# A change to a kernel

A Trainium2 kernel in Tile. Each change is traced through the code before it is run; then its result is given, and at the end why.

## The inputs

From the reference program:

~~~python
D_MODEL = 1024
BATCH = 1
SEQ = 256
DEPTH = 2
CHUNK = 64
N_MIXERS = 2
N_CONV_LAYERS = (DEPTH + 1) // 2
N_MLA_LAYERS = DEPTH // 2
D_FF = 2816
FFN_RES_WEIGHT = 0.5
CONV_WIDTH = 31
N_HEADS = 8
QK_NOPE = 128
QK_ROPE = 64
V_HEAD = 128
Q_LORA = 512
KV_LORA = 256
ROPE_THETA = 10000.0
Q_BLOCK = 128
RMS_EPS = 1e-6
POS_OFFSET_MAX = 65536
kernel_name = "hybrid_conformer_conv_mla_macaron"
_drawn_inputs = setup_inputs
def setup_inputs(seed: int = 0) -> dict:
    key = jax.random.key(seed)
    ks = jax.random.split(key, 24)
    f32 = jnp.float32
    def w(k, shape, fan_in):
        return jax.random.normal(k, shape, f32) * (fan_in ** -0.5)
    def gain(k, shape):
        return 1.0 + 0.02 * jax.random.normal(k, shape, f32)
    x = jax.random.normal(ks[0], (BATCH, SEQ, D_MODEL), f32)
    offset = jax.random.randint(ks[1], (BATCH, 1), 0, POS_OFFSET_MAX, dtype=jnp.int32)
    positions = offset + jnp.arange(SEQ, dtype=jnp.int32)[None, :]
    return {
        "x": x,
        "positions": positions,
        "ffn_norm1": gain(ks[2], (DEPTH, D_MODEL)),
        "ffn1_w1": w(ks[3], (DEPTH, D_MODEL, D_FF), D_MODEL),
        "ffn1_w3": w(ks[4], (DEPTH, D_MODEL, D_FF), D_MODEL),
        "ffn1_w2": w(ks[5], (DEPTH, D_FF, D_MODEL), D_FF),
        "mix_norm": gain(ks[6], (DEPTH, D_MODEL)),
        "ffn_norm2": gain(ks[7], (DEPTH, D_MODEL)),
        "ffn2_w1": w(ks[8], (DEPTH, D_MODEL, D_FF), D_MODEL),
        "ffn2_w3": w(ks[9], (DEPTH, D_MODEL, D_FF), D_MODEL),
        "ffn2_w2": w(ks[10], (DEPTH, D_FF, D_MODEL), D_FF),
        "conv_w_pw1": w(ks[11], (N_CONV_LAYERS, D_MODEL, 2 * D_MODEL), D_MODEL),
        "conv_w_dw": w(ks[12], (N_CONV_LAYERS, CONV_WIDTH, D_MODEL), CONV_WIDTH),
        "conv_norm": gain(ks[13], (N_CONV_LAYERS, D_MODEL)),
        "conv_w_pw2": w(ks[14], (N_CONV_LAYERS, D_MODEL, D_MODEL), D_MODEL),
        "mla_w_a": w(ks[15], (N_MLA_LAYERS, D_MODEL, Q_LORA + KV_LORA + QK_ROPE), D_MODEL),
        "mla_q_norm": gain(ks[16], (N_MLA_LAYERS, Q_LORA)),
        "mla_kv_norm": gain(ks[17], (N_MLA_LAYERS, KV_LORA)),
        "mla_w_uq": w(ks[18], (N_MLA_LAYERS, Q_LORA, N_HEADS, QK_NOPE + QK_ROPE), Q_LORA),
        "mla_w_ukv": w(ks[19], (N_MLA_LAYERS, KV_LORA, N_HEADS, QK_NOPE + V_HEAD), KV_LORA),
        "mla_w_o": w(ks[20], (N_MLA_LAYERS, N_HEADS * V_HEAD, D_MODEL), N_HEADS * V_HEAD),
        "final_norm": gain(ks[21], (D_MODEL,)),
    }
def setup_inputs(seed=0):
    import zlib
    import numpy as np
    out = dict(_drawn_inputs(seed))
    spreads = {}
    factors = {'ffn_norm1': 4.755,
     'mix_norm': 4.206,
     'ffn_norm2': 5.764,
     'conv_norm': 3.963,
     'mla_q_norm': 8.0,
     'mla_kv_norm': 8.0,
     'final_norm': 2.762}
    for name, (base, spread) in spreads.items():
        noise = np.random.default_rng([zlib.crc32(name.encode()), seed]).standard_normal(out[name].shape)
        drawn = base * np.exp(spread * noise) if base else spread * noise
        out[name] = __import__('jax').numpy.asarray(drawn.astype(out[name].dtype))
    for name, factor in factors.items():
        out[name] = (out[name] * factor).astype(out[name].dtype)
    return out
~~~

## The kernel

This version passes the check below. Parts that the changes do not touch are left out, as marked.

~~~python
import math
from contextlib import ExitStack
import numpy as np
import concourse.bass as bass
import concourse.tile as tile
from concourse import mybir
from concourse.masks import make_identity
from concourse._compat import with_exitstack
F32 = mybir.dt.float32
F32R = mybir.dt.float32r
BF16 = mybir.dt.bfloat16
I32 = mybir.dt.int32
AF = mybir.ActivationFunctionType
ALU = mybir.AluOpType
AX = mybir.AxisListType
P = 128
D = 1024
S = 256
NT = S // P
KT = D // P
DFF = 2816
NF = DFF // P
HB = 2048
CHUNK = 64
TAPS = 31
PAD = TAPS - 1
H = 8
NOPE = 128
ROPE = 64
VH = 128
QL = 512
KVL = 256
THETA = 10000.0
EPS = 1e-6
RAW_BUFS = 4
W_BUFS = 4
WARM = 23
PIECES = 2
BEHIND = 6
FAST = (0, 2, 4, 6, 8)
CONV_DVE = ((0, 0, 22, 0), (0, 0, 31, 1), (2, 0, 31, 2), (3, 22, 31, 2), (5, 0, 31, 2), (7, 0, 25, None))
CONV_POOL = ((0, 22, 31, 0), (1, 0, 31, 0), (1, 0, 31, 1), (3, 0, 22, 2), (6, 0, 25, None))
CONV_PE = ((6, 25, 31), (7, 25, 31))
CONV_FIRST = (0, 1)
CONV_LAST = (6, 7)
CONV_QUAD = 4
PH = 4
QO = 9
QT = S // PH
CONV_ORDER = (0, 2, 1, 3, 4, 5, 6, 7)
CONV_PLAIN = 4
SCALE = float((NOPE + ROPE) ** -0.5)
GCOL = {}
# ... lines 54 to 58 left out
NG = _n
def _parts(x, n, bits):
    out = []
    for _ in range(n):
        e = math.frexp(x)[1] - bits
        p = math.floor(x * 2.0 ** -e) * 2.0 ** e
        out.append(p)
        x -= p
    return out + [x]
@with_exitstack
def trunk(ctx: ExitStack, tc: tile.TileContext, x, xt, pos, invf, gains, gfin, wdw, wq,
          f1w13, f1w2, f2w13, f2w2, cw1, cw2, wa, wuq, wukv, wo, out):
    nc = tc.nc
    const = ctx.enter_context(tc.tile_pool(name="const", bufs=1))
    rawp = ctx.enter_context(tc.tile_pool(name="raw", bufs=RAW_BUFS))
    wp = ctx.enter_context(tc.tile_pool(name="w", bufs=W_BUFS))
    xp = ctx.enter_context(tc.tile_pool(name="x", bufs=1))
    tmp = ctx.enter_context(tc.tile_pool(name="tmp", bufs=2))
    small = ctx.enter_context(tc.tile_pool(name="small", bufs=4))
    dram = ctx.enter_context(tc.tile_pool(name="dram", bufs=1, space=bass.MemoryType.DRAM))
    ps = ctx.enter_context(tc.tile_pool(name="ps", bufs=1, space=bass.MemoryType.PSUM))
    n_uid = [0]
    def uid(s):
        n_uid[0] += 1
        return f"{s}_{n_uid[0]}"
    BANKS = {"A": 4, "B": 3, "C": 1}
    def bank(tag, name):
        return ps.tile([P, 512], F32, tag=tag, name=uid(name), bufs=BANKS[tag])
# ... lines 87 to 108 left out
    def order(ins, first):
        tc.add_manual_dep(ins.ins, first.name, mybir.DependencyInfo(
            mybir.DependencyClass.NoSync, mybir.DependencyReason.DATA), reason="order")
    def behind(ins):
        for first in ahead_of.get(ins.ins.engine, [])[-BEHIND:]:
            order(ins, first)
    def load(src, pieces=1):
        if isinstance(src, tuple) and src[0] == "fast":
            return load_fast(src[1])
        if isinstance(src, tuple):
            raw = rawp.tile([P, HB], F32, tag="raw", name=uid("raw"))
# ... lines 120 to 122 left out
        raw = rawp.tile([P, HB], F32, tag="raw", name=uid("raw"))
        hi = wp.tile([P, HB], F32R, tag="hi", name=uid("hi"))
        lo = wp.tile([P, HB], F32R, tag="lo", name=uid("lo"))
# ... lines 126 to 134 left out
    def load_fast(src):
        raw = rawp.tile([P, HB], F32, tag="raw", name=uid("raw"))
        sums = rawp.tile([P, HB], F32, tag="raw", name=uid("sums"))
# ... lines 138 to 144 left out
        for x, cols in ((raw, ((0, 512), (1024, 2048))), (sums, ((0, 1024), (1024, 2048)))):
            hi = wp.tile([P, HB], F32R, tag="hi", name=uid("hi"))
            lo = wp.tile([P, HB], F32R, tag="lo", name=uid("lo"))
# ... lines 148 to 152 left out
    def urgent(f):
        def g(*args, **kw):
            traced = nc.cur_bb.bb.instructions
            n = len(traced)
            with tc.high_priority():
                r = f(*args, **kw)
            last = {ins.engine: ins for ins in traced[n:]}
            for engine, ins in last.items():
                ahead_of.setdefault(engine, []).append(ins)
            return r
        return g
    def slots(b):
        return 2 if isinstance(blocks[b], tuple) and blocks[b][0] == "fast" else 1
    def load_ahead(ahead=W_BUFS - 2):
        b = n_used[0]
        while b < len(blocks) and slots(b) <= ahead:
            ahead -= slots(b)
            b += 1
        load_to(b)
    def load_to(last):
        while len(loaded) < last:
            loaded.append(load(blocks[len(loaded)], PIECES))
    def weights(n=1, more=True, ahead=W_BUFS - 2):
        out = []
        for _ in range(n):
            n_used[0] += 1
            if more:
                load_ahead(ahead)
            else:
                load_ahead(0)
            out.append(loaded[n_used[0] - 1])
        return out
    G = const.tile([P, NG], F32, name="G")
    h = [const.tile([P, D], F32, name=f"h{tb}") for tb in range(NT)]
    nc.scalar.dma_start(G, gains)
    xraw = rawp.tile([P, HB], F32, tag="raw", name="xraw")
    xk = xraw.rearrange("p (k t) -> p k t", t=S)
    nc.scalar.dma_start(xk[:, 1:2], xt[:, 1:2])
    first_raw = [rawp.tile([P, HB], F32, tag="raw", name=uid("raw")) for _ in range(2)]
    first_dma = []
    def fetch(to, src):
        dma = nc.sync.dma_start(to, src)
        if first_dma:
            order(dma, first_dma[-1].ins)
        first_dma.append(dma)
# ... lines 198 to 205 left out
    ident = const.tile([P, P], F32, name="ident")
    make_identity(nc, ident)
    neghalf = const.tile([P, 1], F32, name="neghalf")
    nc.gpsimd.memset(neghalf, -0.5)
    nc.scalar.activation(const.tile([P, 1], F32, name="silu"), neghalf, AF.Silu)
    still = const.tile([P, 256], BF16, name="still")
    nc.vector.memset(still, 0.0)
    def keep_warm(n, tag="C", after=None):
        b = bank(tag, "warm")
        for _ in range(n):
            mm = nc.tensor.matmul(b[:, :256], still[:, :P], still, start=True, stop=True)
            if after is not None:
                order(mm, after.ins)
    keep_warm(WARM)
    def mm3(o, ah, al, bh, bl, start, stop, after=()):
        mm = nc.tensor.matmul(o, ah, bl, start=start, stop=False)
        for a in after:
            order(mm, a.ins)
        nc.tensor.matmul(o, ah, bh, start=False, stop=False)
        return nc.tensor.matmul(o, al, bh, start=False, stop=stop)
    def some(o, kinds, ah, al, bh, bl, start, stop):
        for n, kind in enumerate(kinds):
            mm = nc.tensor.matmul(o, al if kind == "x" else ah, bl if kind == "l" else bh,
                                  start=start and n == 0, stop=stop and n == len(kinds) - 1)
        return mm
    def tbs(tb):
        return slice(tb * P, (tb + 1) * P)
    def rstd(src, n, name, scale_in=1.0):
        ss = small.tile([P, 2], F32, tag="ss", name=uid("ss"))
        for i in range(2):
            squares(ss, src, n, i, scale_in)
        return power(ss, n, name)
    def squares(ss, src, n, i, scale_in=1.0):
        nh = n // 2
        junk = tmp.tile([P, 512], F32, tag="s", name=uid("junk"))
        nc.scalar.activation(junk[:, :nh], src[:, i * nh:(i + 1) * nh], AF.Square, scale=scale_in,
                             accum_out=ss[:, i:i + 1])
    def power(ss, n, name):
        ms = small.tile([P, 2], F32, tag="ms", name=uid("ms"))
        nc.gpsimd.tensor_tensor(ms[:, 0:1], ss[:, 0:1], ss[:, 1:2], op=ALU.add)
        nc.gpsimd.tensor_scalar(ms[:, 1:2], ms[:, 0:1], 1.0 / n, EPS, op0=ALU.mult, op1=ALU.add)
        r = small.tile([P, 1], F32, tag="r", name=uid(name))
        nc.gpsimd.tensor_tensor(r, ms[:, 1:2], neghalf, op=ALU.pow)
        return r
    def transposed(src, q, n, after=(), turned=None):
        b = bank("B", "tp")
        for j in range(n):
            tp = nc.tensor.transpose(b[:, j * P:(j + 1) * P], src[:, (q + j) * P:(q + j + 1) * P], ident)
            if turned is not None:
                turned.append(tp)
            for a in after:
                order(tp, a.ins)
        return b
    @urgent
    def split_rows(src, q, n, gcol, dh, dl, tb, after=(), low_after=(), turned=None):
# ... lines 261 to 272 left out
    class Norm:
        def __init__(self, gname, half=False):
            self.col = GCOL[gname]
            self.half = half
            self.whole = False
            self.xh = xp.tile([P, KT, S], F32R, tag="Xh", name=uid("Xh"))
            self.xl = xp.tile([P, KT, S], F32R, tag="Xl", name=uid("Xl"))
            self.r = [None] * NT
            self.rh = [None] * NT
            self.turned = ()
            self.between = None
        def part(self, tb, q, after=(), low_after=()):
            split_rows(h[tb], 4 * q, 4, self.col, self.xh, self.xl, tb, after, low_after,
                       self.between if tb == 1 else None)
        @urgent
        def rms(self, tb):
            self.r[tb] = rstd(h[tb], D, "R")
            if self.half:
                r = small.tile([P, 1], F32, tag="rh", name=uid("rh"))
                nc.gpsimd.tensor_scalar(r, self.r[tb], 0.5, None, op0=ALU.mult)
                self.rh[tb] = r
        def early(self, i):
            if i == 1:
                self.part(0, 0)
            elif i == 2:
                self.part(0, 1)
                self.rms(0)
            elif i == 3:
                self.part(1, 0)
        def late(self):
            if not self.whole:
                self.part(1, 1)
                self.rms(1)
    @urgent
    def first_rows(X):
        act_last = dve_last = None
        for i in range(2):
            loaded.append((wp.tile([P, HB], F32R, tag="hi", name=uid("hi")),
                           wp.tile([P, HB], F32R, tag="lo", name=uid("lo"))))
# ... lines 312 to 331 left out
    class Plain:
        def __init__(self, gname, act):
            self.col = GCOL[gname]
            self.x = xp.tile([P, KT, S], F32, tag="Xh", name=uid("Xp"))
            self.ss = [small.tile([P, 2], F32, tag="ss", name=uid("ss")) for _ in range(NT)]
            self.turned = []
            self.dg = [xp.tile([P, P], F32, tag=f"dR{tb}", name=uid("dR")) for tb in range(NT)]
        @urgent
        def half(self, tb, i):
            squares(self.ss[tb], h[tb], D, i)
            if tb == 0 and i == 1:
                nc.scalar.activation(small.tile([P, 1], F32, tag="silu", name="sigm"), self.ss[0][:, 1:], AF.Sigmoid)
        @urgent
        def diagonal(self, tb):
            r = power(self.ss[tb], D, "R")
            nc.vector.tensor_scalar(self.dg[tb], ident, r, None, op0=ALU.mult)
        @urgent
        def turn(self, tb, q, after=()):
# ... lines 350 to 363 left out
        def early(self, i):
            self.half(i // 2, i % 2)
            if i % 2 == 1:
                self.diagonal(i // 2)
            if i == 2:
                for q in range(2):
                    self.turn(0, q)
        def late(self, after):
            for q in range(2):
                self.turn(1, q, after)
    class Final:
        def __init__(self, act):
            self.act = act
            self.gf = act.tile([P, D], F32, tag="gf", name="gf")
            nc.sync.dma_start(self.gf, gfin.partition_broadcast(P))
            self.e = [None] * NT
            self.n = [0] * NT
            self.y = {}
        def piece(self, tb, c):
            n = c.stop - c.start
            t = self.act.tile([P, 512], F32, tag="hg", name=uid("hg"), bufs=4)
            q = small.tile([P, 1], F32, tag="fq", name=uid("fq"))
            junk = tmp.tile([P, 512], F32, tag="s", name=uid("junk"))
# ... lines 387 to 390 left out
            if self.n[tb] < D:
                e = small.tile([P, 1], F32, tag="fe", name=uid("fe"))
# ... lines 393 to 395 left out
            r = small.tile([P, 1], F32, tag="r", name=uid("R"))
            m = small.tile([P, 1], F32, tag="ms", name=uid("ms"))
# ... lines 398 to 406 left out
    class Rows:
        def __init__(self, zh, zl, nk, last=False, sh=None, sl=None):
            self.zh, self.zl, self.nk, self.last = zh, zl, nk, last
            self.sh, self.sl = sh, sl
            self.o = {(tb, d): bank("A", "o") for tb in range(NT) for d in range(2)}
            self.begun = set()
            self.early = max(i for i in range(nk // 2 - 2) if sh is None or i not in FAST)
        def begin(self, key):
            first = key not in self.begun
            self.begun.add(key)
            return first
        def mm(self, part, i, tb, d, o, key, f1, o0=0, o1=512, after=()):
            hi, lo = part
            for j in range(2):
                f = 2 * i + j
                c = slice(j * D + d * 512 + o0, j * D + d * 512 + o1)
                mm3(o, self.zh[:, f, tbs(tb)], self.zl[:, f, tbs(tb)], hi[:, c], lo[:, c], self.begin(key),
                    f == f1 - 1, after)
        def block(self, i):
            part, = weights(1, True, W_BUFS - 1)
            for tb in range(NT):
                for d in range(2):
                    apart = self.last and (tb, d) == (1, 1)
                    self.mm(part, i, tb, d, self.o[tb, d], (tb, d), 2 * self.early + 2 if apart else self.nk)
# ... lines 431 to 447 left out
        def fold(self):
            p1, q6, p5, q7 = self.p
            left, right = slice(0, 512), slice(512, D)
            s1, w, z = (tmp.tile([P, 512], F32, tag="s", name=uid("fold")) for _ in range(3))
            v, y = (tmp.tile([P, 512], F32, tag="g", name=uid("fold")) for _ in range(2))
# ... lines 453 to 461 left out
        def finish(self, make_next, act):
            nb = self.nk // 2
            parts = weights(2)
            def add(tb, c, o):
                nc.vector.tensor_add(h[tb][:, c], o, h[tb][:, c])
            if self.last:
# ... lines 468 to 485 left out
    def ffn(X, make_next, beside=lambda: None):
        with tc.tile_pool(name=uid("ffn"), bufs=1) as act:
            return ffn_in(act, X, make_next, beside)
    def ffn_in(act, X, make_next, beside):
        Gh = act.tile([P, NF, S], F32R, tag="Gh", name=uid("Gh"))
        Gl = act.tile([P, NF, S], F32R, tag="Gl", name=uid("Gl"))
        Sh = act.tile([P, 3 * len(FAST), P], F32R, tag="Sh", name=uid("Sh"))
        Sl = act.tile([P, 3 * len(FAST), P], F32R, tag="Sl", name=uid("Sl"))
        first = {}
        def split(dh, dl, x):
            nc.scalar.copy(dh, x)
            nc.vector.tensor_sub(dl, x, dh.bitcast(F32))
        def combine(i, b0, b1):
            n = FAST.index(i)
            sx = act.tile([P, 4, P], F32, tag="sx", name=uid("sx"))
            v = sx.rearrange("p s (i q) -> p s i q", q=32)
            sub = lambda o, a, b: nc.gpsimd.tensor_tensor(o, a, b, op=ALU.subtract)
            sub(v[:, 3], b1[:, 0], b1[:, 1])
            sub(v[:, 0], b0[:, 0], v[:, 3])
            sub(v[:, 1], b1[:, 0], b0[:, 0])
            sub(v[:, 2], b0[:, 1], v[:, 0])
            split(Sh[:, 3 * n:3 * n + 3, :], Sl[:, 3 * n:3 * n + 3, :], sx[:, :3, :])
            split(Gh[:, 2 * i, tbs(1)], Gl[:, 2 * i, tbs(1)], sx[:, 3, :])
        def turn(c, tb, w, g):
            n = w // P
            t = act.tile([P, 512], F32, tag="gt", name=uid("gt"), bufs=2)
            nc.vector.transpose(t[:, :w], g[:, :w].rearrange("p (t j q) -> p j t q", t=n, q=32))
            d = dram.tile([P, w], F32, tag="gd", name=uid("gd"), bufs=4)
# ... lines 514 to 516 left out
            b = act.tile([P, 512], F32, tag="gb", name=uid("gb"), bufs=3)
# ... lines 518 to 528 left out
        for c in range(6):
# ... lines 530 to 567 left out
            for tb in range(NT):
                s = tmp.tile([P, 512], F32, tag="s", name=uid("s"))
                nc.scalar.activation(s[:, :w], u[0, tb][:, :w], AF.Silu, scale=X.r[tb])
                g = tmp.tile([P, 512], F32, tag="g", name=uid("g"))
                nc.vector.scalar_tensor_tensor(g[:, :w], u[0, tb][:, w:] if both else u[1, tb], X.rh[tb], s[:, :w],
                                               op0=ALU.mult, op1=ALU.mult)
                turn(c, tb, w, g)
        o = Rows(Gh, Gl, NF, make_next is Final, Sh, Sl)
        for i in range(NF // 2 - 2):
            (o.fast if i in FAST else o.block)(i)
            beside()
        return o.finish(make_next, act)
    def conv(X, make_next):
        with tc.tile_pool(name="conv", bufs=1) as act:
            return conv_in(act, X, make_next)
    def conv_in(act, X, make_next):
        ones = const.tile([P, P], F32, name="ones")
        nc.gpsimd.memset(ones, 1.0)
        V = act.tile([P, KT, PAD + S], F32, tag="V", name="V")
        nc.gpsimd.memset(V[:, :, :PAD], 0.0)
        Y = act.tile([P, KT, S], F32, tag="Y", name="Y")
        load_to(conv_block[3] + 1)
        WQ = act.tile([P, 4, QO, P], F32, tag="WQ", name="WQ")
        nc.sync.dma_start(WQ, wq)
        VQ = act.tile([P, 4, QO - 1 + QT], F32, tag="VQ", name="VQ")
        nc.gpsimd.memset(VQ[:, :, :QO - 1], 0.0)
        YQ = act.tile([P, PH, QT], F32, tag="YQ", name="YQ")
        acc = [bank(t, "acc") for t in "CB"]
        for a in acc:
            behind(nc.vector.memset(a, 0.0))
        def products(i, part, t, u, after=None):
            w = loaded[conv_block[i]]
            for k in range(KT):
                c = slice(k * 2 * P + part * P, k * 2 * P + (part + 1) * P)
                mm = nc.tensor.matmul(u[:, t], w[:, c], X.x[:, k, t], start=(k == 0), stop=(k == KT - 1))
                if after is not None:
                    order(mm, after.ins)
            return mm
        @urgent
        def glu(i, t, gate, u):
            n = t.stop - t.start
            sg = tmp.tile([P, 512], F32, tag="s", name=uid("sg"))
            nc.scalar.activation(sg[:, :n], gate[:, t], AF.Sigmoid)
            if i == CONV_QUAD:
                v = act.tile([P, PH, QT], F32, tag="vq", name="vq")
                by_phase = lambda a: a.rearrange("p (t f) -> p f t", f=PH)
                nc.vector.tensor_mul(v, by_phase(u[:, t]), by_phase(sg[:, :n]))
                d = dram.tile([P, S], F32, name="vqd")
                nc.sync.dma_start(d, v.rearrange("p f t -> p (f t)"))
                dv = d.rearrange("(g c) (f t) -> f c g t", c=32, t=QT)
                for f in range(PH):
                    nc.sync.dma_start(VQ[32 * f:32 * f + 32, :, QO - 1:], dv[f])
                return
            nc.vector.tensor_mul(V[:, i, PAD + t.start:PAD + t.stop], u[:, t], sg[:, :n])
        def quad(after):
            b = bank("A", "quad")
            for g in range(4):
                for o in range(QO):
                    mm = nc.tensor.matmul(b[:, g * QT:(g + 1) * QT], WQ[:, g, o, :],
                                          VQ[:, g, QO - 1 - o:QO - 1 - o + QT], start=(o == 0), stop=(o == QO - 1))
                    order(mm, after.ins)
            back(b)
            return mm
        @urgent
        def back(b):
            y = act.tile([P, S], F32, tag="vq", name="yq")
            nc.scalar.copy(y, b[:, :S])
            d = dram.tile([P, S], F32, name="yqd")
            nc.sync.dma_start(d, y)
            dv = d.rearrange("(f c) (g t) -> g c f t", c=32, t=QT)
            for g in range(4):
                nc.sync.dma_start(YQ[32 * g:32 * g + 32], dv[g])
        def made(k, t):
            if k != CONV_QUAD:
                return Y[:, k, t], lambda a: a
            return (YQ.rearrange("p f t -> p t f")[:, t.start // PH:t.stop // PH],
                    lambda a: a.rearrange("p (t f) -> p t f", f=PH))
        every = slice(0, S)
        steps = [(i, tbs(tb)) for tb in range(NT) for i in CONV_FIRST]
        steps += [(i, every) for i in range(KT) if i not in CONV_FIRST + CONV_LAST]
        steps += [(i, tbs(tb)) for tb in range(NT) for i in CONV_LAST]
        before = None
        for n, (i, t) in enumerate(steps):
            load_to(conv_block[min(i + 2, KT - 1)] + 1)
            gate, u = bank("A", "gate"), bank("A", "u")
            products(i, 1, t, gate, before)
            mm = products(i, 0, t, u)
            before = mm
            glu(i, t, gate, u)
            if n == 0:
                X.late((mm,))
            if i == CONV_LAST[0] - 1:
                before = quad(mm)
        last_product = before
        behind(nc.scalar.activation(small.tile([P, 1], F32, tag="silu", name="silu2"), neghalf, AF.Silu))
        load_to(conv_block[-4] + 1)
        n_used[0] = max(conv_block.values()) + 1
        part = {}
        odd = {}
        slot = [0]
        def taps_dve(k, j0, j1, t, after={}):
            slot[0] ^= 1
            c = slice(slot[0] * S, slot[0] * S + t.stop - t.start)
            out = Y[:, k, t]
            for j in range(j0, j1):
                v, w = V[:, k, j + t.start:j + t.stop], dw[:, k, j:j + 1]
                y = acc[(j - j0) % 2][:, c]
                if j - j0 < 2:
                    ins = nc.vector.tensor_scalar(y, v, w, None, op0=ALU.mult)
                else:
                    ins = nc.vector.scalar_tensor_tensor(out if j == j1 - 1 else y, v, w, y, op0=ALU.mult, op1=ALU.add)
                if j in after:
                    order(ins, after[j].ins)
                if j > j0:
                    order(ins, before.ins)
                before = ins
            nc.vector.tensor_add(out, acc[(j1 - j0) % 2][:, c], out)
        last_prod = [None]
        def taps_pool(k, j0, j1, t):
            if j1 - j0 < TAPS and k not in part:
                part[k] = act.tile([P, S], F32, name=uid("part"))
            if k not in odd:
                odd[k] = act.tile([P, S], F32, tag="odd", name=uid("odd"))
            y = [(part[k] if k in part else Y[:, k, :])[:, t], odd[k][:, t]]
            for j in range(j0, j1):
                v, w = V[:, k, j + t.start:j + t.stop], dw[:, k, j:j + 1]
                o = y[(j - j0) % 2]
                if j - j0 < 2:
                    nc.scalar.activation(o, v, AF.Copy, scale=w)
                else:
                    p = act.tile([P, S], F32, tag="prod", name=uid("prod"), bufs=6)
                    p = p[:, :t.stop - t.start]
                    last_prod[0] = nc.scalar.activation(p, v, AF.Copy, scale=w)
                    nc.gpsimd.tensor_tensor(o, o, p, op=ALU.add)
            nc.gpsimd.tensor_tensor(y[0], y[0], y[1], op=ALU.add)
        def taps_pe(t, done):
            b = bank("A", "y")
            y = {}
            for i, (k, j0, j1) in enumerate(CONV_PE):
                y[k] = b[:, i * P:(i + 1) * P]
                for j in range(j0, j1):
                    mm = nc.tensor.matmul(y[k], diag[k][:, j - j0, :], V[:, k, j + t.start:j + t.stop],
                                          start=(j == j0), stop=(j == j1 - 1))
                    done.append(mm)
            return y
        msb = {}
        sq = {}
        def square(k, t):
            if k not in sq:
                sq[k] = act.tile([P, S], F32, tag="sq", name=uid("sq"), bufs=4)
            y, view = made(k, t)
            return nc.scalar.activation(view(sq[k][:, t]), y, AF.Square)
        def total(k, tb):
            i = CONV_ORDER.index(k)
            if tb not in msb:
                msb[tb] = bank("B", "ms")
            return nc.tensor.matmul(msb[tb][:, :1], sq[k][:, tbs(tb)], ones[:, :1], start=(i == 0),
                                    stop=(i == KT - 1))
        Z = act.tile([P, KT, S], F32, tag="Z", name="Z")
        Zh = act.tile([P, KT - CONV_PLAIN, S], F32R, tag="Zh", name="Zh")
        Zl = act.tile([P, KT - CONV_PLAIN, S], F32R, tag="Zl", name="Zl")
# ... lines 729 to 732 left out
        def normed(tb, after=()):
            ms = small.tile([P, 1], F32, tag="msc", name=uid("msc"))
            on_dve = [nc.vector.tensor_scalar(ms, msb[tb][:, :1], 1.0 / D, EPS, op0=ALU.mult, op1=ALU.add)]
            rc = small.tile([P, 1], F32, tag="rc", name=uid("rc"))
            nc.gpsimd.tensor_tensor(rc, ms, neghalf, op=ALU.pow)
            dg = act.tile([P, P], F32, tag="dg", name=uid("dg"), bufs=2)
            nc.scalar.activation(dg, ident, AF.Copy, scale=rc)
            rb = bank("AC"[tb], "rb")
            brow[tb] = nc.tensor.matmul(rb[:, :P], ones, dg, start=True, stop=True)
            for a in after:
                order(brow[tb], a.ins)
            for k in rows_order:
                z = act.tile([P, P], F32, tag="z", name=uid("z"), bufs=6)
                y_, view = made(k, tbs(tb))
                zi = nc.vector.tensor_mul(view(z), y_, view(rb[:, :P]))
                g = G[:, g0 + k:g0 + k + 1]
                nc.scalar.activation(Z[:, k, tbs(tb)], z, AF.Silu, scale=g)
                if k < KT - CONV_PLAIN:
                    nc.scalar.activation(Zh[:, k, tbs(tb)], z, AF.Silu, scale=g)
                    nc.vector.tensor_sub(Zl[:, k, tbs(tb)], Z[:, k, tbs(tb)], Zh[:, k, tbs(tb)].bitcast(F32))
            return on_dve[0], zi
        halves = (tbs(0), tbs(1), every)
        for items, taps in ((CONV_DVE, taps_dve), (CONV_POOL, taps_pool)):
            for k, j0, j1, half in items:
                if half is not None:
                    taps(k, j0, j1, halves[half])
        for k, j0, j1, half in CONV_POOL:
            if half is not None and j1 - j0 < TAPS:
                t = halves[half]
                nc.vector.tensor_add(Y[:, k, t], Y[:, k, t], part[k][:, t])
        late = (CONV_QUAD, CONV_LAST[0] - 1)
        for k in CONV_ORDER:
            if k not in CONV_LAST + late:
                square(k, every)
        y, done = {}, {0: [], 1: []}
        sums = {}
        steps_of = {}
        def taps(tb):
            for items, f in ((CONV_DVE, taps_dve), (CONV_POOL, taps_pool)):
                for k, j0, j1, half in items:
                    if half is None:
                        f(k, j0, j1, tbs(tb), *([steps_of] if f is taps_dve else []))
        taps(0)
        for k in late:
            order(square(k, every), last_prod[0].ins)
        for k in CONV_ORDER:
            if k not in CONV_LAST:
                for i in range(NT):
                    order(total(k, i), last_product.ins)
        for tb in range(NT):
            y[tb] = taps_pe(tbs(tb), done[tb])
        def ends(tb, after, after_row):
            t = tbs(tb)
            @urgent
            def add():
                for k in CONV_LAST:
                    a = nc.vector.tensor_add(Y[:, k, t], y[tb][k], part[k][:, t] if k in part else Y[:, k, t])
                    square(k, t)
                for k in CONV_LAST:
                    sums[tb] = total(k, tb)
                    order(sums[tb], after.ins)
                return a
            a = add()
            ms, z = normed(tb, (after_row,))
            steps_of.update({0: a, 4: ms, 9: z})
        n = len(done[1])
        ends(0, done[1][n // 2 + 1], done[1][n * 3 // 4 + 1])
        taps(1)
        o = {}
        def mm(n, tb, d):
            f = rows_order[n]
            after = ()
            if (tb, d) == (0, 0):
                after = {4: [sums[1]], 6: [brow[1]]}[n] if n in (4, 6) else ()
            w = loaded[conv_block[-1 - f // 2]]
            c = slice(f % 2 * D + d * 512, f % 2 * D + d * 512 + 512)
            start, stop = n == 0, n == KT - 1
            if f >= KT - CONV_PLAIN:
                return nc.tensor.matmul(o[tb, d], Z[:, f, tbs(tb)], w[:, c], start=start, stop=stop)
            else:
                hi, lo = w
                return mm3(o[tb, d], Zh[:, f, tbs(tb)], Zl[:, f, tbs(tb)], hi[:, c], lo[:, c], start, stop, after)
        @urgent
        def add(tb, d):
            c = slice(d * 512, d * 512 + 512)
            nc.vector.tensor_add(h[tb][:, c], o[tb, d], h[tb][:, c])
        nxt = None
        for tb in range(NT):
# ... lines 821 to 840 left out
    def rope_tables():
        pi = const.tile([P, NT], I32, name="pi")
        fetch(pi, pos)
        fr = const.tile([P, 32], F32, name="fr")
        fetch(fr, invf)
        pf = const.tile([P, NT], F32, name="pf")
        nc.vector.tensor_copy(pf, pi)
        ang = const.tile([P, NT, 32], F32, name="ang")
        for tb in range(NT):
# ... lines 850 to 853 left out
        k = const.tile(shape, F32, name="turns")
        nc.vector.tensor_scalar(k, a, 1.0 / (2 * math.pi), magic, op0=ALU.mult, op1=ALU.add)
        nc.vector.tensor_scalar(k, k, -magic, None, op0=ALU.add)
        kh = const.tile(shape, F32, name="turns_h")
        nc.vector.tensor_scalar(kh, k, 1.0 / 2048, magic, op0=ALU.mult, op1=ALU.add)
        nc.vector.tensor_scalar(kh, kh, -magic, 2048.0, op0=ALU.add, op1=ALU.mult)
        kl = const.tile(shape, F32, name="turns_l")
        nc.vector.tensor_sub(kl, k, kh)
        r = const.tile(shape, F32, name="red")
# ... lines 863 to 868 left out
        ra = const.tile(shape, F32, name="red_abs")
# ... lines 870 to 872 left out
        cc = const.tile([P, NT, 2, 32], F32, name="cc")
        sn = const.tile([P, NT, 2, 32], F32, name="sn")
# ... lines 875 to 881 left out
    def rope(dst, src, n, cc, sn, tb):
        w = n * 64
        t1 = tmp.tile([P, 512], F32, tag="s", name=uid("rp1"))
        t2 = tmp.tile([P, 512], F32, tag="g", name=uid("rp2"))
        a = t1[:, :w].rearrange("p (n i f) -> p n i f", i=2, f=32)
        b = t2[:, :w].rearrange("p (n i f) -> p n i f", i=2, f=32)
        full = [P, n, 2, 32]
        nc.vector.tensor_tensor(a, src, cc[:, tb, :, :].unsqueeze(1).to_broadcast(full), op=ALU.mult)
        for i in range(2):
            nc.vector.tensor_tensor(b[:, :, i, :], src[:, :, 1 - i, :],
                                    sn[:, tb, i, :].unsqueeze(1).to_broadcast([P, n, 32]), op=ALU.mult)
        nc.vector.tensor_add(dst, t1[:, :w], t2[:, :w])
    def mla(X, make_next, cc, sn):
        with tc.tile_pool(name="mla", bufs=1) as act:
            return mla_in(act, X, make_next, cc, sn)
    def mla_in(act, X, make_next, cc, sn):
        R = X.r
        CQ = act.tile([P, H, S], F32R, tag="CQ", name="CQ")
        CQh, CQl = CQ[:, :4, :], CQ[:, 4:, :]
        CKh = act.tile([P, 2, S], F32R, tag="CKh", name="CKh")
        CKl = act.tile([P, 2, S], F32R, tag="CKl", name="CKl")
        KR = act.tile([P, 2, S], F32, tag="KR", name="KR")
        nc.gpsimd.memset(KR, 0.0)
        mq = const.tile([P, P], BF16, name="mq")
        nc.gpsimd.memset(mq, 0.0)
        nc.gpsimd.memset(mq[0:1, :CHUNK], 1.0)
        mk = const.tile([P, CHUNK], BF16, name="mk")
        nc.gpsimd.memset(mk, 0.0)
        nc.gpsimd.memset(mk[0:1, :], -1e30)
        def low(parts, w, tb):
            u = bank("A", "a")
            for a in range(2):
                hi, lo = parts[a]
                for j in range(4):
                    k = 4 * a + j
                    mm3(u[:, :w], X.xh[:, k, tbs(tb)], X.xl[:, k, tbs(tb)], hi[:, j * w:(j + 1) * w],
                        lo[:, j * w:(j + 1) * w], k == 0, k == KT - 1)
            return u
        @urgent
        def normed(u, n, tb):
            r2 = rstd(u[:, :n], n, "r2", scale_in=R[tb])
            rr = small.tile([P, 1], F32, tag="rr", name=uid("rr"))
            nc.gpsimd.tensor_tensor(rr, r2, R[tb], op=ALU.mult)
            cn = act.tile([P, n], F32, tag=f"cn{n}", name=uid("cn"), bufs=2)
            nc.vector.tensor_scalar(cn, u[:, :n], rr, None, op0=ALU.mult)
            return cn
        def key_rope(u, tb):
            kx = act.tile([P, 64], F32, tag="kx", name=uid("kx"), bufs=2)
            nc.vector.tensor_scalar(kx, u[:, KVL:KVL + ROPE], R[tb], None, op0=ALU.mult)
            kd = act.tile([P, 2, 64], F32, tag="kd", name=uid("kd"), bufs=2)
            for i in range(2):
                rope(kd[:, i, :], kx.rearrange("p (n i f) -> p n i f", n=1, i=2), 1, cc, sn, tb)
            return kd.rearrange("p i f -> p (i f)")
        parts = weights(2, False)
        cq, ck, kd = [], [], []
        for tb in range(NT):
# ... lines 938 to 943 left out
        for tb in range(NT):
# ... lines 945 to 948 left out
        QR = act.tile([P, 4, S], F32, tag="QR", name="QR")
        KN = xp.tile([P, H, S], F32, tag="Xh", name="KN")
        QN = xp.tile([P, H, S], F32, tag="Xl", name="QN")
        VV = act.tile([P, NT, H * VH], F32, tag="VV", name="VV")
        def nope(part, dst, nk, ch, cl, width, h0, heads):
            hi, lo = part
            for i in range(heads[0], heads[1], 2):
                b = bank("A", "nope")
                for e in range(2):
                    for k in range(nk):
                        c = slice(k * width + (i + e) * P, k * width + (i + e + 1) * P)
                        mm3(b[:, e * S:(e + 1) * S], hi[:, c], lo[:, c], ch[:, k, :], cl[:, k, :],
                            k == 0, k == nk - 1)
                nc.scalar.copy(dst[:, h0 + i:h0 + i + 2, :], b.rearrange("p (e t) -> p e t", t=S))
        (hi, lo), = weights()
        qr = []
        for tb in range(NT):
# ... lines 966 to 972 left out
            q = act.tile([P, 512], F32, tag="cn512", name=uid("qrope"), bufs=2)
            rope(q, u.rearrange("p (n i f) -> p n i f", i=2, f=32), H, cc, sn, tb)
            qr.append(q)
        part, = weights()
# ... lines 977 to 982 left out
        for tb in range(NT):
# ... lines 984 to 988 left out
        for tb in range(NT):
# ... lines 990 to 995 left out
        Oh = act.tile([P, H, S], F32R, tag="Oh", name="Oh")
        Ol = act.tile([P, H, S], F32R, tag="CQ", name="Ol")
        def scores(hd):
            b = bank("B", "sc")
            sc = {0: b[:, :P], 1: b[:, P:P + S]}
            for qb in range(NT):
                n = (qb + 1) * P
                nc.tensor.matmul(sc[qb], QN[:, hd, tbs(qb)], KN[:, hd, :n], start=True, stop=False)
                nc.tensor.matmul(sc[qb], QR[:, hd // 2, tbs(qb)], KR[:, hd % 2, :n], start=False, stop=False)
                nc.tensor.matmul(sc[qb][:, n - CHUNK:n], mq, mk, start=False, stop=True)
            return softmax(sc)
        @urgent
        def softmax(sc):
            nm = small.tile([P, NT], F32, tag="nm", name=uid("nm"))
            sm = small.tile([P, NT], F32, tag="sm", name=uid("sm"))
            pr = act.tile([P, 3 * P], F32, tag="pr", name=uid("pr"), bufs=3)
# ... lines 1012 to 1022 left out
        def probs(pr):
            b = transposed(pr, 0, 3)
            pt = act.tile([P, 3 * P], F32, tag="ptT", name=uid("ptT"), bufs=2)
            nc.scalar.copy(pt, b[:, :3 * P])
            return pt
        def values(hd, pt):
            b = bank("C", "pv")
            nc.tensor.matmul(b[:, :S], VV[:, 0, hd * VH:(hd + 1) * VH], pt[:, :S], start=True, stop=False)
            nc.tensor.matmul(b[:, P:S], VV[:, 1, hd * VH:(hd + 1) * VH], pt[:, S:], start=False, stop=True)
            nc.scalar.copy(Oh[:, hd, :], b[:, :S])
            nc.vector.tensor_sub(Ol[:, hd, :], b[:, :S], Oh[:, hd, :].bitcast(F32))
        pr, pt = {}, {}
        pr[0] = scores(0)
        part, = weights()
# ... lines 1037 to 1050 left out
    dw = const.tile([P, KT, TAPS], F32, name="dw")
    diag = {}
    apart = ExitStack()
    dpool = apart.enter_context(tc.tile_pool(name="diag", bufs=1))
    def diagonals():
        fetch(dw, wdw)
        for k, j0, j1 in CONV_PE:
            diag[k] = dpool.tile([P, j1 - j0, P], F32, name=f"diag{k}")
            for j in range(j0, j1):
                behind(nc.scalar.activation(diag[k][:, j - j0, :], ident, AF.Copy, scale=dw[:, k, j:j + 1]))
                yield
    todo = diagonals()
    def beside():
        for _ in range(4):
            next(todo, None)
    X = Norm("ffn1_0", half=True)
    first_rows(X)
    X.whole = True
    X = ffn(X, lambda act: Plain("mix_0", act), beside)
    for _ in todo:
        pass
    X = conv(X, lambda act: Norm("ffn2_0", half=True))
    apart.close()
    X = ffn(X, lambda act: Norm("ffn1_1", half=True))
    X = ffn(X, lambda act: Norm("mix_1"))
    cc, sn = rope_tables()
    X = mla(X, lambda act: Norm("ffn2_1", half=True), cc, sn)
# ... lines 1078 to 1082 left out
    def cols(w, width):
        k, n = w.shape
        return c(w.reshape(k // P, P, n // width, width).transpose(2, 1, 0, 3)).reshape(n // width, P, -1)
    def up(w1, w3):
        a = [cols(w[:, :2560], 512).reshape(5, P, 2, HB).transpose(0, 2, 1, 3).reshape(10, P, HB) for w in (w1, w3)]
        b = cols(np.concatenate([w1[:, 2560:], w3[:, 2560:]], axis=1), 512)
        b = b.reshape(1, P, 2, HB).transpose(2, 0, 1, 3)
        return np.stack([np.concatenate([a[i], b[i]]) for i in range(2)])
    def rows(w):
        k, n = w.shape
        return c(w.reshape(k // (2 * P), 2, P, n).transpose(0, 2, 1, 3)).reshape(k // (2 * P), P, 2 * n)
    def halves(w):
        k, n = w.shape
        return c(w.reshape(2, k // (2 * P), P, n).transpose(0, 2, 1, 3)).reshape(2, P, -1)
# ... lines 1097 to 1143 left out
def build(shapes):
    import concourse.bacc as _bacc
    nc = _bacc.Bacc("TRN2", target_bir_lowering=False, num_devices=1, dynamic_dma_scratch_size=1024)
    args = [nc.dram_tensor(f"in_{n}", s, mybir.dt.from_np(np.dtype(d)), kind="ExternalInput").ap()
            for n, s, d in shapes]
    out = nc.dram_tensor("out", (S, D), F32, kind="ExternalOutput").ap()
    with tile.TileContext(nc, schedule_with_timeline_sim=True) as tc:
        trunk(tc, *args, out)
    return nc
def kernel(**inputs):
    from concourse.bass_utils import run_bass_kernel_spmd as _run
    arrays = _layout(**{k: np.asarray(v) for k, v in inputs.items()})
    nc = build([(n, a.shape, a.dtype) for n, a in arrays.items()])
    r = _run(nc, [{f"in_{n}": a for n, a in arrays.items()}], core_ids=[0])
    return r.results[0]["out"].reshape(1, S, D)
~~~

## The check

Each version is built for the chip and then run in the instruction-level simulator with its race detector on. The run must end, and the outputs must be finite and agree with the reference within bounds. A version can fail by a data race, a semaphore race, a deadlock, NaN or inf, wrong values, a read of memory that it has not written, or a refusal by the build. The simulator fills memory that was never written with NaN and refuses most reads of bytes that still belong to an earlier tile. Tile gives a tile its slot at its first write; tiles of one tag take their slots in the order in which the code first writes them, while other ready work may be reordered; a deadlock over slots is found when the kernel is built.

## Change 1, to the kernel above

~~~diff
--- before.py
+++ after.py
@@ -38,9 +38,10 @@
 PIECES = 2
 BEHIND = 6
 FAST = (0, 2, 4, 6, 8)
-CONV_DVE = ((0, 0, 22, 0), (0, 0, 31, 1), (2, 0, 31, 2), (3, 22, 31, 2), (5, 0, 31, 2), (7, 0, 25, None))
-CONV_POOL = ((0, 22, 31, 0), (1, 0, 31, 0), (1, 0, 31, 1), (3, 0, 22, 2), (6, 0, 25, None))
-CONV_PE = ((6, 25, 31), (7, 25, 31))
+CONV_DVE = ((0, 0, 31, 0), (0, 0, 31, 1), (2, 0, 31, 2), (3, 22, 31, 2), (5, 0, 31, 2), (7, 0, 23, 0), (7, 0, 31, 1))
+CONV_POOL = ((1, 0, 31, 0), (1, 0, 31, 1), (3, 0, 22, 2), (6, 0, 25, 0), (7, 23, 31, 0), (6, 0, 25, 1))
+CONV_PE = ((6, 25, 31),)
+CONV_GATES = {2: {22: 4}, 5: {10: 6, 18: 7}}
 CONV_FIRST = (0, 1)
 CONV_LAST = (6, 7)
 CONV_QUAD = 4
@@ -592,9 +593,10 @@
         VQ = act.tile([P, 4, QO - 1 + QT], F32, tag="VQ", name="VQ")
         nc.gpsimd.memset(VQ[:, :, :QO - 1], 0.0)
         YQ = act.tile([P, PH, QT], F32, tag="YQ", name="YQ")
-        acc = [bank(t, "acc") for t in "CB"]
-        for a in acc:
-            behind(nc.vector.memset(a, 0.0))
+        both = bank("C", "acc")
+        behind(nc.vector.memset(both, 0.0))
+        acc = [both[:, :S], both[:, S:]]
+        ybank = bank("B", "y")
         def products(i, part, t, u, after=None):
             w = loaded[conv_block[i]]
             for k in range(KT):
@@ -603,6 +605,7 @@
                 if after is not None:
                     order(mm, after.ins)
             return mm
+        gated = {}
         @urgent
         def glu(i, t, gate, u):
             n = t.stop - t.start
@@ -611,14 +614,14 @@
             if i == CONV_QUAD:
                 v = act.tile([P, PH, QT], F32, tag="vq", name="vq")
                 by_phase = lambda a: a.rearrange("p (t f) -> p f t", f=PH)
-                nc.vector.tensor_mul(v, by_phase(u[:, t]), by_phase(sg[:, :n]))
+                gated[i, t.start] = nc.vector.tensor_mul(v, by_phase(u[:, t]), by_phase(sg[:, :n]))
                 d = dram.tile([P, S], F32, name="vqd")
                 nc.sync.dma_start(d, v.rearrange("p f t -> p (f t)"))
                 dv = d.rearrange("(g c) (f t) -> f c g t", c=32, t=QT)
                 for f in range(PH):
                     nc.sync.dma_start(VQ[32 * f:32 * f + 32, :, QO - 1:], dv[f])
                 return
-            nc.vector.tensor_mul(V[:, i, PAD + t.start:PAD + t.stop], u[:, t], sg[:, :n])
+            gated[i, t.start] = nc.vector.tensor_mul(V[:, i, PAD + t.start:PAD + t.stop], u[:, t], sg[:, :n])
         def quad(after):
             b = bank("A", "quad")
             for g in range(4):
@@ -637,6 +640,18 @@
             dv = d.rearrange("(f c) (g t) -> g c f t", c=32, t=QT)
             for g in range(4):
                 nc.sync.dma_start(YQ[32 * g:32 * g + 32], dv[g])
+        def taps_pe(t, done, after=None):
+            y = {}
+            for i, (k, j0, j1) in enumerate(CONV_PE):
+                y[k] = ybank[:, i * S + t.start:i * S + t.stop]
+                for j in range(j0, j1):
+                    mm = nc.tensor.matmul(y[k], diag[k][:, j - j0, :], V[:, k, j + t.start:j + t.stop],
+                                          start=(j == j0), stop=(j == j1 - 1))
+                    if after is not None:
+                        order(mm, after.ins)
+                    done.append(mm)
+            return y
+        y, done = {}, {0: [], 1: []}
         def made(k, t):
             if k != CONV_QUAD:
                 return Y[:, k, t], lambda a: a
@@ -656,18 +671,18 @@
             glu(i, t, gate, u)
             if n == 0:
                 X.late((mm,))
-            if i == CONV_LAST[0] - 1:
+            if (i, t.start) == (CONV_LAST[-1], 0):
                 before = quad(mm)
+                y[0] = taps_pe(tbs(0), done[0], before)
+                before = done[0][-1]
         last_product = before
         behind(nc.scalar.activation(small.tile([P, 1], F32, tag="silu", name="silu2"), neghalf, AF.Silu))
         load_to(conv_block[-4] + 1)
         n_used[0] = max(conv_block.values()) + 1
         part = {}
         odd = {}
-        slot = [0]
         def taps_dve(k, j0, j1, t, after={}):
-            slot[0] ^= 1
-            c = slice(slot[0] * S, slot[0] * S + t.stop - t.start)
+            c = slice(0, t.stop - t.start)
             out = Y[:, k, t]
             for j in range(j0, j1):
                 v, w = V[:, k, j + t.start:j + t.stop], dw[:, k, j:j + 1]
@@ -676,18 +691,20 @@
                     ins = nc.vector.tensor_scalar(y, v, w, None, op0=ALU.mult)
                 else:
                     ins = nc.vector.scalar_tensor_tensor(out if j == j1 - 1 else y, v, w, y, op0=ALU.mult, op1=ALU.add)
-                if j in after:
-                    order(ins, after[j].ins)
+                for a in [after[j]] if j in after else []:
+                    order(ins, a.ins)
+                if j in CONV_GATES.get(k, ()):
+                    order(ins, gated[CONV_GATES[k][j], 0].ins)
                 if j > j0:
                     order(ins, before.ins)
                 before = ins
             nc.vector.tensor_add(out, acc[(j1 - j0) % 2][:, c], out)
         last_prod = [None]
-        def taps_pool(k, j0, j1, t):
+        def taps_pool(k, j0, j1, t, after={}):
             if j1 - j0 < TAPS and k not in part:
                 part[k] = act.tile([P, S], F32, name=uid("part"))
             if k not in odd:
-                odd[k] = act.tile([P, S], F32, tag="odd", name=uid("odd"))
+                odd[k] = act.tile([P, S], F32, tag=f"odd{k % 2}", name=uid("odd"))
             y = [(part[k] if k in part else Y[:, k, :])[:, t], odd[k][:, t]]
             for j in range(j0, j1):
                 v, w = V[:, k, j + t.start:j + t.stop], dw[:, k, j:j + 1]
@@ -698,18 +715,11 @@
                     p = act.tile([P, S], F32, tag="prod", name=uid("prod"), bufs=6)
                     p = p[:, :t.stop - t.start]
                     last_prod[0] = nc.scalar.activation(p, v, AF.Copy, scale=w)
-                    nc.gpsimd.tensor_tensor(o, o, p, op=ALU.add)
+                    ins = nc.gpsimd.tensor_tensor(o, o, p, op=ALU.add)
+                    if "power" in after and j >= j0 + 6:
+                        order(last_prod[0], after["diagonal"].ins)
+                        order(ins, after["power"].ins)
             nc.gpsimd.tensor_tensor(y[0], y[0], y[1], op=ALU.add)
-        def taps_pe(t, done):
-            b = bank("A", "y")
-            y = {}
-            for i, (k, j0, j1) in enumerate(CONV_PE):
-                y[k] = b[:, i * P:(i + 1) * P]
-                for j in range(j0, j1):
-                    mm = nc.tensor.matmul(y[k], diag[k][:, j - j0, :], V[:, k, j + t.start:j + t.stop],
-                                          start=(j == j0), stop=(j == j1 - 1))
-                    done.append(mm)
-            return y
         msb = {}
         sq = {}
         def square(k, t):
@@ -734,9 +744,9 @@
             ms = small.tile([P, 1], F32, tag="msc", name=uid("msc"))
             on_dve = [nc.vector.tensor_scalar(ms, msb[tb][:, :1], 1.0 / D, EPS, op0=ALU.mult, op1=ALU.add)]
             rc = small.tile([P, 1], F32, tag="rc", name=uid("rc"))
-            nc.gpsimd.tensor_tensor(rc, ms, neghalf, op=ALU.pow)
+            power_ = nc.gpsimd.tensor_tensor(rc, ms, neghalf, op=ALU.pow)
             dg = act.tile([P, P], F32, tag="dg", name=uid("dg"), bufs=2)
-            nc.scalar.activation(dg, ident, AF.Copy, scale=rc)
+            diagonal = nc.scalar.activation(dg, ident, AF.Copy, scale=rc)
             rb = bank("AC"[tb], "rb")
             brow[tb] = nc.tensor.matmul(rb[:, :P], ones, dg, start=True, stop=True)
             for a in after:
@@ -750,28 +760,28 @@
                 if k < KT - CONV_PLAIN:
                     nc.scalar.activation(Zh[:, k, tbs(tb)], z, AF.Silu, scale=g)
                     nc.vector.tensor_sub(Zl[:, k, tbs(tb)], Z[:, k, tbs(tb)], Zh[:, k, tbs(tb)].bitcast(F32))
-            return on_dve[0], zi
+            return on_dve[0], power_, diagonal, zi
         halves = (tbs(0), tbs(1), every)
         for items, taps in ((CONV_DVE, taps_dve), (CONV_POOL, taps_pool)):
             for k, j0, j1, half in items:
-                if half is not None:
+                if k not in CONV_LAST:
                     taps(k, j0, j1, halves[half])
         for k, j0, j1, half in CONV_POOL:
-            if half is not None and j1 - j0 < TAPS:
+            if k not in CONV_LAST and j1 - j0 < TAPS:
                 t = halves[half]
                 nc.vector.tensor_add(Y[:, k, t], Y[:, k, t], part[k][:, t])
         late = (CONV_QUAD, CONV_LAST[0] - 1)
         for k in CONV_ORDER:
             if k not in CONV_LAST + late:
                 square(k, every)
-        y, done = {}, {0: [], 1: []}
         sums = {}
         steps_of = {}
+        shared = [(k, half) for k, j0, j1, half in CONV_POOL if j1 - j0 < TAPS]
         def taps(tb):
             for items, f in ((CONV_DVE, taps_dve), (CONV_POOL, taps_pool)):
                 for k, j0, j1, half in items:
-                    if half is None:
-                        f(k, j0, j1, tbs(tb), *([steps_of] if f is taps_dve else []))
+                    if k in CONV_LAST and half == tb:
+                        f(k, j0, j1, tbs(tb), steps_of)
         taps(0)
         for k in late:
             order(square(k, every), last_prod[0].ins)
@@ -779,24 +789,27 @@
             if k not in CONV_LAST:
                 for i in range(NT):
                     order(total(k, i), last_product.ins)
-        for tb in range(NT):
-            y[tb] = taps_pe(tbs(tb), done[tb])
+        y[1] = taps_pe(tbs(1), done[1], last_product)
         def ends(tb, after, after_row):
             t = tbs(tb)
             @urgent
             def add():
                 for k in CONV_LAST:
-                    a = nc.vector.tensor_add(Y[:, k, t], y[tb][k], part[k][:, t] if k in part else Y[:, k, t])
+                    x = [y[tb][k]] if k in y[tb] else []
+                    x += [part[k][:, t]] if (k, tb) in shared else []
+                    x += [Y[:, k, t]] if any(i[0] == k for i in CONV_DVE) else []
+                    if len(x) > 1:
+                        a = nc.vector.tensor_add(Y[:, k, t], *x)
                     square(k, t)
                 for k in CONV_LAST:
                     sums[tb] = total(k, tb)
                     order(sums[tb], after.ins)
                 return a
             a = add()
-            ms, z = normed(tb, (after_row,))
-            steps_of.update({0: a, 4: ms, 9: z})
+            ms, pw, dg, z = normed(tb, (after_row,))
+            steps_of.update({0: a, 4: ms, 9: z, "power": pw, "diagonal": dg})
         n = len(done[1])
-        ends(0, done[1][n // 2 + 1], done[1][n * 3 // 4 + 1])
+        ends(0, done[1][1], done[1][n - 1])
         taps(1)
         o = {}
         def mm(n, tb, d):
~~~

### Trace

1. The diff in order.
 - Constants: taps of channel blocks 0 and 7 move between DVE, Pool and PE; `CONV_PE` has one entry; `CONV_GATES` is new.
 - Accumulators: `both` is one tag "C" bank split into two 256-column views; `ybank` takes tag "B".
 - `glu` records its multiply in `gated`; `taps_pe` moves up and uses `ybank`; `quad` and `taps_pe` for rows 0 run after step (7, rows 0).
 - `taps_dve` loses its slot toggle and gains gate edges. `taps_pool` gets `after` and tags `odd0`/`odd1`.
 - `normed` returns four instructions; the tap loops select by `CONV_LAST` and `half`; `ends` sums a list; two PE edges are re-indexed.

2. Does every channel block still get 31 taps on 256 rows? Block 0: DVE 0–31 on rows 0 and again on rows 1. Block 1: Pool, both halves. Blocks 2 and 5: DVE, every row. Block 3: Pool 0–22 and DVE 22–31. Block 4: `quad`. Block 6: Pool 0–25 on each half plus PE 25–31. Block 7: rows 0 have DVE 0–23 plus Pool 23–31, rows 1 have DVE 0–31. The selectors agree: `if k not in CONV_LAST` runs blocks 0–5 once, and `half == tb` runs 6 and 7 once per half. Coverage is complete.

3. Are the parts joined correctly in `add`? `shared` is [(3,2),(6,0),(7,0),(6,1)].
 - Rows 0, k=6: `y[0]` has key 6, part is shared, no DVE entry: Y = y + part. k=7: part plus Y.
 - Rows 1, k=6: y plus part. k=7: x = [Y] only, so no add; Y was finished by `taps_dve`. `a` still comes from k=6.
 - `part[7]` has only columns 0–127 written, and (7,1) is absent from `shared`, so its NaN columns are not read. `Y[:, 6]` is first written by the add, before `square(6, t)`.
 - Each add has at most one PSUM input.

4. Does the accumulator parity hold? For 31 taps, j=30 uses `acc[0]` and writes `out`; the last add takes `acc[31 % 2]` = `acc[1]`. For (7,0,23): j=22 uses `acc[0]`, and 23 % 2 = 1. For (3,22,31): offset 8 uses `acc[0]`, and 9 % 2 = 1. Slices are at most 256 wide, inside each view, and the first two taps overwrite, so reusing the same columns without the toggle carries nothing stale. DVE alone touches `both`: no other engine can collide there, and each instruction has one PSUM tensor input.

5. Can `ybank` be corrupted by two groups in one bank? i=0 only, so rows 0 take columns 0–127 and rows 1 take 128–255. The Trainium skill's PSUM page says a `first_mm` clears bits over the whole bank, not data. The rows-0 group has six matmuls and ends with stop at j=30, before the rows-1 group starts; `last_product` is later on PE than `done[0][-1]`, through `products(i, 1, t, gate, before)`. Nothing accumulates onto rows 0 afterwards. The DVE read of `y[0]` against PE writes of rows 1 is a same-tile, same-bank pair across engines, which Tile serialises.

6. Are the operands of the early `taps_pe` written? It runs after `glu(7, rows 0)`. It reads `V[:, 6, 25:153]` up to `V[:, 6, 30:158]`. Columns 25–29 come from the PAD memset and 30–157 from `glu(6, rows 0)`. Rows 1 end at column 285 = 30 + 255, written by `glu(6, rows 1)`, which is traced before `y[1]`. `diag[6]` holds six slices filled before `conv`, since `for _ in todo` drains the generator. `quad` runs two steps later than before; VQ comes from block 4, and YQ is read only afterwards.

7. Do the PSUM slots close? Tag B has 3 banks. `ybank` gets its slot at its first write, inside the step loop, after the transpose work that `X.late` may do at n=0. Next come `msb[0]` and `msb[1]`, in code order: three live banks. Later row transposes can take the bank of `msb[0]` once `normed(0)` has read it. Tag C has one: `rb` of `normed(1)` follows the last access to `both`, in `taps_dve(7, 0, 31, rows 1)`, whose result `ends(1)` needs anyway through `square(7)`. Tag A loses the old y bank. Lines 821 to 840, which call `ends(1)`, are left out.

8. Can the `odd` tags deadlock? `odd1` goes to k=1 (both halves consecutively), then 3, then 7; each finishes before the next tile is first written. `odd0` belongs to k=6 alone, so `odd[6]` stays valid across block 7 for rows 1. Under the old single tag, k=7 would have displaced it between the halves; the parity tag closes that. `prod` has six slots, and every product is consumed by its own add.

9. Do the new edges form a cycle?
 - Gates: block 2 at j=22 after `gated[4,0]`; block 5 at 10 after `gated[6,0]` and at 18 after `gated[7,0]`. The three keys exist, since those steps start at row 0. All are DVE multiplies that need PE products and a sigmoid, not taps.
 - Rows-1 Pool work: from j=6, the ACT product follows `diagonal` and the Pool add follows `power`. These depend on `ms` of rows 0, then totals, squares, and the rows-0 taps. The late squares were ordered behind `last_prod[0]` taken after `taps(0)`, so no path returns to rows-1 products.
 - In `taps(0)` `steps_of` is empty, so the "power" branch is skipped; integer keys serve DVE and string keys Pool.
 - `done[1]` has six entries: index 1 and n−1=5 are valid. `sums[0]` waits for `done[1][1]`, which needs only V, diag and `last_product`.
 - Each edge joins two instructions of one engine.

10. Do `sq` slots still turn over? Blocks 0,2,1,3 fill four. Block 4 waits for both totals of block 0, ordered after `last_product`, which needs no square. Blocks 6 and 7 wait for totals already traced. That is acyclic.

11. Space: `odd` grows by one tile of 256×4 = 1024 bytes, `part` stays at three tiles (3, 6, 7), and dropping `diag[7]` releases 6×128×4 = 3072 bytes. The net is smaller.

12. Names: `y` and `done` are bound before the step loop and not rebound in the printed lines; `back`, `taps_dve` and `taps_pool` use local `y`. `normed` returns four and `ends` unpacks four.

13. Weighing: no step leads to a failure. The riskiest new access is the DVE read of `ybank` rows 0 beside PE writes of rows 1 in the same bank; Tile's same-bank ordering and the disjoint columns of `i * S + t.start` close it. The residual risk lies in the unprinted tail of `conv_in` and in slot scheduling. A pass is the forecast.

Verdict before the run: it passes the check (chance of passing: 84 in 100).

### Result

The version passed the check.

## Why change 1 passed

A near version deadlocked:

~~~text
DeadlockException: Deadlock detected!
Tile odd_418_2486 (needed by I-2488, InstActivation from kernel.py::713) is waiting for a slot of tag 'odd' of pool 'conv' (bufs=1); all of that tag's slots are held by odd_393_2412.
Tile raw_513_2912 (needed by I-2915, InstDMACopy from kernel.py::130) is waiting for a slot of tag 'raw' of pool 'raw' (bufs=4); all of that tag's slots are held by raw_305_1987, raw_306_1989, raw_480_2737, raw_483_2745.
If the tiles on a line above must be live at the same time, raise bufs= for their tag or give some of them another tag.
  line 1169, in kernel: nc = build([(n, a.shape, a.dtype) for n, a in arrays.items()])
[cut]
~~~

From that version to this one:

~~~diff
--- before.py
+++ after.py
@@ -705,5 +705,5 @@
                 part[k] = act.tile([P, S], F32, name=uid("part"))
             if k not in odd:
-                odd[k] = act.tile([P, S], F32, tag="odd", name=uid("odd"))
+                odd[k] = act.tile([P, S], F32, tag=f"odd{k % 2}", name=uid("odd"))
             y = [(part[k] if k in part else Y[:, k, :])[:, t], odd[k][:, t]]
             for j in range(j0, j1):
~~~

The easiest place to break is the scratch tile of `taps_pool`. `odd[6]` is made for rows 0 and used again for rows 1, because `CONV_POOL` holds `(6, 0, 25, 0), (7, 23, 31, 0), (6, 0, 25, 1)`. Block 7's `odd` is first written between the two uses.

The near version gave all blocks `tag="odd"` with one slot. Its message shows one `odd` tile, needed by an InstActivation, waiting while another holds the only slot; the message names no block, but the `uid` numbers do: after `odd_393` the 23 `prod` tiles of `(6, 0, 25, 0)` and block 7's `part` take 394 to 417, so `odd_393` is block 6's and `odd_418` is block 7's. The holder is released only after rows 1 of block 6. Those products and adds, from `j >= j0 + 6`, are ordered behind `after["diagonal"]` and `after["power"]` of rows 0, which need block 7's rows-0 result and so the waiting tile. That is a cycle.

`tag=f"odd{k % 2}"` breaks it: `odd0` holds only block 6, and `odd1` serves 1, 3 and 7 in turn, none needed again after its successor starts. The `raw` line of the message is likely a consequence. The rule, a slot is kept until the last access of its tile, comes from the message and Tile's release rule. The kernel before the change used one tag safely: block 6 was its only late Pool block.

On a chip. No chip run of this version is shown, and a pass in the simulator leaves that open.

The trace in hindsight. The forecast was right. Step 8 decided it, with step 9 supplying the edges of the cycle. Step 8 is false in "k=7 would have displaced it between the halves": a held slot is not displaced, so block 7's tile waits, and the near version deadlocked. Step 5's reason is incomplete: only the gate product takes `before`, while `products(i, 0, t, u)` takes none; the order rests also on gate and `u` sharing tag "A", whose tiles are first written in code order. The other recounted numbers hold. Step 7 rested partly on left-out lines of the tail and of `turn`. The pass settles its slot doubt for this build.

To carry over. When a tap split makes a later block use scratch between two halves of an earlier one, check that a single-slot tag is not held across a half ordered behind the block that waits.
